# A change to a kernel

A Trainium2 kernel in raw Bass. Each change is traced through the code before it is run; then its result is given, and at the end why.

## The inputs

From the reference program:

~~~python
D_MODEL = 1024
BATCH = 1
SEQ = 256
DEPTH = 1
DEC_BATCH = 8
DEC_SEQ = 4
PAST_LEN = 2048
PAGE_SIZE = 128
H_A = 4
DK_A = 128
DV_A = 128
D_A = H_A * DK_A
DV_TOT_A = H_A * DV_A
HGRN_CHUNK = 64
H_B = 8
HD_B = 64
D_B = H_B * HD_B
LORA_W = 64
LORA_A = 64
LORA_G = 128
RW_START = 2 * D_A + 2 * DV_TOT_A
RW_COLS = 3 * D_B + LORA_W + LORA_A + LORA_G
GATE_START = RW_START + RW_COLS
D_IN = GATE_START + 2 * D_MODEL
N_EXPERTS = 32
TOP_K = 4
D_FF = 1024
SWIGLU_LIMIT = 7.0
SWIGLU_ALPHA = 1.702
MOE_BLOCK = 128
EPS = 1e-6
RWKV_GN_EPS = 64e-5
kernel_name = "hgrn2_rwkv7_gated_moe_decode_step"
_drawn_inputs = setup_inputs
def setup_inputs(seed: int = 0) -> dict:
    key = jax.random.key(seed)
    ks = jax.random.split(key, 32)
    def nrm(k, shape, scale):
        return jax.random.normal(k, shape, jnp.float32) * scale
    return {
        "x_prompt": nrm(ks[0], (BATCH, SEQ, D_MODEL), 1.0),
        "x_sample": nrm(ks[1], (DEC_BATCH, DEC_SEQ, D_MODEL), 1.0),
        "state_hgrn": nrm(ks[2], (DEPTH, DEC_BATCH, H_A, DK_A, DV_A), 0.5),
        "state_rwkv": nrm(ks[3], (DEPTH, DEC_BATCH, H_B, HD_B, HD_B), 0.3),
        "state_shift": nrm(ks[4], (DEPTH, DEC_BATCH, D_MODEL), 1.0),
        "norm1_w": 1.0 + nrm(ks[5], (DEPTH, D_MODEL), 0.02),
        "w_in": nrm(ks[6], (DEPTH, D_MODEL, D_IN), D_MODEL ** -0.5),
        "hgrn_lb_logits": nrm(ks[7], (DEPTH + 1, D_A), 0.5),
        "hgrn_gnorm_w": 1.0 + nrm(ks[8], (DEPTH, DV_A), 0.02),
        "rwkv_mu": jax.random.uniform(ks[9], (DEPTH, RW_COLS), jnp.float32),
        "rwkv_w0": nrm(ks[10], (DEPTH, D_B), 0.5),
        "rwkv_w2": nrm(ks[11], (DEPTH, LORA_W, D_B), 0.5 * LORA_W ** -0.5),
        "rwkv_a0": nrm(ks[12], (DEPTH, D_B), 0.1),
        "rwkv_a2": nrm(ks[13], (DEPTH, LORA_A, D_B), 0.5 * LORA_A ** -0.5),
        "rwkv_g2": nrm(ks[14], (DEPTH, LORA_G, D_B), LORA_G ** -0.5),
        "rwkv_k_k": 0.85 + nrm(ks[15], (DEPTH, D_B), 0.02),
        "rwkv_k_a": 1.0 + nrm(ks[16], (DEPTH, D_B), 0.02),
        "rwkv_r_k": nrm(ks[17], (DEPTH, H_B, HD_B), 0.1),
        "rwkv_ln_w": 1.0 + nrm(ks[18], (DEPTH, D_B), 0.02),
        "rwkv_ln_b": nrm(ks[19], (DEPTH, D_B), 0.02),
        "w_branch_a": nrm(ks[20], (DEPTH, DV_TOT_A, D_MODEL), DV_TOT_A ** -0.5),
        "w_branch_b": nrm(ks[21], (DEPTH, D_B, D_MODEL), D_B ** -0.5),
        "w_out": nrm(ks[22], (DEPTH, D_MODEL, D_MODEL), D_MODEL ** -0.5),
        "norm2_w": 1.0 + nrm(ks[23], (DEPTH, D_MODEL), 0.02),
        "router_w": nrm(ks[24], (DEPTH, D_MODEL, N_EXPERTS), D_MODEL ** -0.5),
        "router_b": nrm(ks[25], (DEPTH, N_EXPERTS), 0.01),
        "expert_w_gu": nrm(ks[26], (DEPTH, N_EXPERTS, D_MODEL, 2 * D_FF), D_MODEL ** -0.5),
        "expert_b_gu": nrm(ks[27], (DEPTH, N_EXPERTS, 2 * D_FF), 0.01),
        "expert_w_down": nrm(ks[28], (DEPTH, N_EXPERTS, D_FF, D_MODEL), D_FF ** -0.5),
        "expert_b_down": nrm(ks[29], (DEPTH, N_EXPERTS, D_MODEL), 0.01),
        "final_norm_w": 1.0 + nrm(ks[30], (D_MODEL,), 0.02),
    }
def setup_inputs(seed=0):
    import zlib
    import numpy as np
    out = dict(_drawn_inputs(seed))
    spreads = {}
    factors = {'rwkv_k_k': 3.53, 'expert_b_gu': 8.0, 'expert_b_down': 8.0, 'final_norm_w': 2.764}
    for name, (base, spread) in spreads.items():
        noise = np.random.default_rng([zlib.crc32(name.encode()), seed]).standard_normal(out[name].shape)
        drawn = base * np.exp(spread * noise) if base else spread * noise
        out[name] = __import__('jax').numpy.asarray(drawn.astype(out[name].dtype))
    for name, factor in factors.items():
        out[name] = (out[name] * factor).astype(out[name].dtype)
    return out
~~~

## The kernel

This version passes the check below. Parts that the changes do not touch are left out, as marked.

~~~python
from contextlib import ExitStack
import concourse.bass as bass
from concourse import mybir
P = 128
F32 = mybir.dt.float32
I32 = mybir.dt.int32
BF16 = mybir.dt.bfloat16
U32 = mybir.dt.uint32
ALU = mybir.AluOpType
ACT = mybir.ActivationFunctionType
AX = mybir.AxisListType
D = 1024
KT = D // P
NP_, NS = 256, 32
NB, TS = 8, 4
NT = NP_ + NS
NX = NT + NB
TILES = [(0, 128), (128, 128), (256, 32)]
# ... lines 19 to 23 left out
FM = 4 * NT
NE, TOPK = 32, 4
DFF = 1024
EPS = 1e-6
# ... lines 28 to 30 left out
SLOTS = 64
# ... lines 32 to 35 left out
RING, CH = 12, 2048
RING_MIX = 4
CPC = 256
N_IN = 23
MIX_CHUNKS = N_IN + 4 + 4
ECH = 12
def bcast(ap, shape):
    return ap.to_broadcast(shape)
def layer_kernel(nc, x_prompt, x_sample, state_hgrn, state_rwkv, state_shift, norm1_w, w_in, hgrn_lb_logits,
# ... lines 45 to 49 left out
    with ctx:
# ... lines 51 to 54 left out
        ring = sb("ring", RING * CH)
        arena = sb("arena", 28392)
# ... lines 57 to 61 left out
        ident = take(128)
# ... lines 63 to 66 left out
        before = take(128)
        ones = take(128)
        head2 = take(2)
        gn_bc = take(128)
# ... lines 71 to 74 left out
        off_lora = at[0]
# ... lines 76 to 92 left out
        fm = [take(FM) for _ in range(12)]
# ... lines 94 to 96 left out
        PL, HR, ZR = scratch[:, 0:5952], scratch[:, 5952:11072], scratch[:, 11072:16384]
# ... lines 98 to 101 left out
        waT = PL[:, 4978:4978 + NT]
        glT = PL[:, 5266:5266 + NT]
        z0, z1 = ZR[:, 0:FM], ZR[:, FM:2 * FM]
        par_rows = scratch[:, 11072 + 3 * D:11072 + 3 * D + 128]
# ... lines 106 to 116 left out
        PM, PQ, phi, Rh = ZR[:, 0:2048], ZR[:, 2048:4096], ZR[:, 4096:4608], ZR[:, 4608:4864]
# ... lines 118 to 121 left out
        bank = [ctx.enter_context(nc.psum_tensor(f"bank{i}", [P, 512], F32)) for i in range(8)]
# ... lines 123 to 128 left out
        epsc = ltake(2)
# ... lines 130 to 135 left out
        rw_sb = fm[9][:, 512:512 + KT * NE]
        tab = fm[11][:, 720:720 + TABS * TW]
        st2 = ltake(96)
        st3 = ltake(24)
# ... lines 140 to 146 stand in the diff
        res2 = fm[0][:, 0:D]
        x2T = xnT[:, 0:KT * NT]
        rt = [off3 + 2 * FM]
        def rtake(n):
            a = arena[:, rt[0]:rt[0] + n]
# ... lines 152 to 171 left out
        sel, gsel = fm[11][:, 0:3 * SLOTS], fm[11][:, 256:256 + 6 * SLOTS]
# ... lines 173 to 176 left out
        def S(name):
            if name not in names:
                names[name] = sem(name)
            return names[name]
        counts = {}
        def done(ins, name):
            ins.then_inc(S(name), 1)
            counts[name] = counts.get(name, 0) + 1
            return counts[name]
        def done_wait(eng, ins, name):
            eng.wait_ge(S(name), done(ins, name))
        ring_loaded = [sem(f"ring_loaded{i}") for i in range(RING_MIX)]
        w_loaded = [sem(f"w_loaded{c}") for c in range(KT)] + ring_loaded
        w_used = sem("w_used")
        v_in = w_in[0].rearrange("(k p) c -> p k c", p=P)
        HGRN0, RW0, GATE0 = 0, 2048, 3840
# ... lines 193 to 199 stand in the diff
            src, k0 = [(ba, 0), (ba, 2), (bb, 0), (bb, 2), (wo, 0), (wo, 2), (wo, 4), (wo, 6)][n]
            return slot.rearrange("p (k c) -> p k c", k=2), src[:, k0:k0 + 2, :]
        v_gu = expert_w_gu[0].rearrange("e (k p) c -> e p k c", p=P)
        v_dn = expert_w_down[0].rearrange("e (k p) c -> e p k c", p=P)
        def w_slot(c):
            s = c + RING_MIX if c < KT else c - KT
            return ring[:, s * CH:(s + 1) * CH]
        def w_load(eng, e, c):
            if c < KT:
                eng.dma_start(w_slot(c), v_gu[bass.ds(e, 1), :, c, :].rearrange("e p c -> (e p) c")).then_inc(w_loaded[c], 16)
            else:
                k = 2 * (c - KT)
                eng.dma_start(w_slot(c).rearrange("p (k c) -> p k c", k=2),
                              v_dn[bass.ds(e, 1), :, k:k + 2, :].rearrange("e p k c -> (e p) k c")).then_inc(w_loaded[c], 16)
        def w_wait(c, i):
            mixer = 0 if c < KT else len(range(c - KT, MIX_CHUNKS, RING_MIX))
            return i * 16 + 16 * (mixer + 1)
        def acc(t, half):
            return bank[2 + 2 * t + half][:, :] if t < 2 else bank[7][NS * half:NS * half + NS, :]
        block = ctx.enter_context(nc.Block())
        def pj_after(n):
# ... lines 221 to 223 left out
        def _(sp):
            for t, (o, n) in enumerate(TILES):
                src = x_prompt[0, o:o + n, :] if t < 2 else x_sample.rearrange("b t d -> (b t) d")
# ... lines 227 to 249 stand in the diff
            for x in (0, 2, 3):
                sp.dma_start(braw[NE * x:NE * x + NE, :], expert_b_gu[0]).then_inc(S("braw_loaded"), 16)
            sp.wait_ge(S("merged"), 8)
            sp.dma_start(bdn, expert_b_down[0]).then_inc(S("bdn_loaded"), 16)
            sp.wait_ge(S("rwp_out"), 16)
            sp.wait_ge(S("ysm_st"), 32)
# ... lines 256 to 262 stand in the diff
            sp.wait_ge(S("blocks"), 1)
            with sp.Fori(0, sp.value_load(nblk[0:1, 1:2], min_val=NE - 1, max_val=TABS - 2)) as i:
                e = sp.value_load(bt[0:1, bass.ds(i + 1, 1)], min_val=0, max_val=NE - 1)
                for c in range(ECH):
                    sp.wait_ge(w_used, i * ECH + (c + 1))
                    w_load(sp, e, c)
            for t, (o, rows) in enumerate(TILES):
                sp.wait_ge(S("xn_done"), 6 + t + 1)
                dst = y_prompt[0, o:o + rows, :] if t < 2 else y_sample.rearrange("b t d -> (b t) d")
                sp.dma_start(dst, xr[0:rows, t, :]).then_inc(S("y_out"), 16)
            sp.wait_ge(S("shift_out"), 32)
            sp.wait_ge(S("hgrn_out"), 32)
            sp.wait_ge(S("rws_out"), 32)
            sp.wait_ge(S("rwp_out"), 16)
            sp.wait_ge(S("y_out"), 48)
        @block.tensor
        def _(pe):
# ... lines 280 to 286 stand in the diff
                    pe.wait_ge(S("shift_loaded"), 16)
                rows = n if t < 2 else NS + NB
                for k in range(KT):
                    b = bank[2 * t + k // 4] if t < 2 else bank[4]
                    c = (k % 4) * 128 if t < 2 else k * 40
                    i = nc.tensor.transpose(b[:, c:c + rows], xn[0:rows, t, k * P:(k + 1) * P], ident[0:rows, 0:rows])
                    if k % 4 == 3 and (t < 2 or k == 7):
                        done(i, "xT_done")
            pe.wait_ge(S("par_loaded"), 16 * 9)
            done(nc.tensor.transpose(bank[5][:, 0:42], par_rows[0:42, :], ident[0:42, 0:42]), "par_T")
            xv = xnT.rearrange("p (k t) -> p k t", k=KT)
            def project(k, n, j, cols):
                slot, _ = mix_chunk(n)
# ... lines 300 to 303 left out
            def bank_free(k):
                if k >= E_BLOCK:
                    pe.wait_ge(S("pj_evac"), max(E_BLOCK, k - 1))
                elif k >= 4:
                    pe.wait_ge(S("pj_evac"), k - 3)
            pe.wait_ge(S("xT_evac"), 5)
            for k in range(22):
                n = k // 2
                if k % 2 == 0:
                    chunk_ready(n)
# ... lines 314 to 319 stand in the diff
                            pe.wait_ge(S("lora_evac"), q - 1)
                        mm(bank[4 + q % 2][:, 0:NT], lora[0:64, q * P:(q + 1) * P], waT[0:64, :], start=True, stop=True)
                        done(mm(bank[6 + q % 2][:, 0:NT], lora[64:128, q * P:(q + 1) * P], waT[64:128, :],
                                start=True, stop=True), "lora_done")
                    for q in range(4):
                        pe.wait_ge(S("ksq"), 1)
                        pe.wait_ge(S("lora_evac"), 3 + min(q, 1))
                        if q >= 2:
                            pe.wait_ge(S("kn_evac"), q - 1)
# ... lines 329 to 331 left out
            for n in range(11, 15):
                chunk_ready(n)
                slot, _ = mix_chunk(n)
                for t, (o, rows) in enumerate(TILES):
                    bank_free(k)
                    for kt in range(KT):
                        i = mm(bank[k % 4][0:rows, 0:CPC], xv[:, kt, o:o + rows], slot[:, kt, :],
                               start=(kt == 0), stop=(kt == KT - 1))
                    done(i, "pj_done")
                    k += 1
                if n == 12:
                    pe.wait_ge(S("bonus_in"), 1)
                    for t, (o, rows) in enumerate(TILES):
                        for q in range(4):
# ... lines 346 to 352 stand in the diff
                    pe.wait_ge(S("smp_in"), 1)
                    srcs = [fm[0], wS, fm[1], fm[9], fm[3], fm[2]]
                    for a, src in enumerate(srcs):
# ... lines 356 to 369 left out
            pe.wait_ge(S("pj_evac"), E_BLOCK)
# ... lines 371 to 457 left out
            for u in range(4):
# ... lines 459 to 484 left out
                for lev in range(4):
                    if lev == 0:
                        pe.wait_ge(S("rw_masked"), 6 * (u + 1))
                    else:
                        pe.wait_ge(S("rw_sq_evac"), 4 * u + lev)
                    src, dst = (PQ[:, 0:1024], PQ[:, 1024:2048])[::1 if lev % 2 else -1]
# ... lines 491 to 502 left out
                    pe.wait_ge(S("rw_sq_evac"), 4 * u + lev + 1)
                    pe.wait_ge(S("rw_X"), 5 * u + lev + 1)
# ... lines 505 to 582 left out
            pe.wait_ge(S("pj_evac"), E_BLOCK + 16)
            for br in range(2):
# ... lines 585 to 591 left out
                for j in range(KT):
# ... lines 593 to 595 left out
                    for kt in range(4):
                        slot, _ = mix_chunk(N_IN + 2 * br + kt // 2)
                        i = mm(bank[n % 2][:, 0:NT], slot[:, kt % 2, j * P:(j + 1) * P],
                               (obT if br else oaT)[:, kt * NT:(kt + 1) * NT], start=(kt == 0), stop=(kt == 3))
                    done(i, "branch")
            pe.wait_ge(S("xr_loaded"), 48)
            pe.wait_ge(S("rwp_end"), 1)
            for t, (o, rows) in enumerate(TILES):
# ... lines 604 to 621 stand in the diff
                for k in range(KT):
                    b, c = (bank[k // 4], (k % 4) * P) if t < 2 else (bank[6], k * NS)
# ... lines 624 to 629 stand in the diff
                for kt in range(KT):
                    i = mm(bank[1][0:rows, t * NE:(t + 1) * NE], x2T[:, kt * NT + o:kt * NT + o + rows],
                           rw_sb[:, kt * NE:(kt + 1) * NE], start=(kt == 0), stop=(kt == KT - 1))
            done(i, "logits")
            pe.wait_ge(S("chosen"), 1)
            for t, (o, rows) in enumerate(TILES):
# ... lines 636 to 667 left out
            with pe.Fori(0, pairs) as i:
                for x in range(2):
# ... lines 670 to 674 left out
                    for c in range(KT):
                        pe.wait_ge(w_loaded[c], i * 32 + (w_wait(c, 0) + 16 * x))
# ... lines 677 to 698 left out
                    for c in range(KT, ECH):
                        pe.wait_ge(w_loaded[c], i * 32 + (w_wait(c, 0) + 16 * x))
                        for kk in range(2):
                            kt = 2 * (c - KT) + kk
                            lhs = actT[:, (kt % 4) * P + SLOTS * (kt // 4):(kt % 4) * P + SLOTS * (kt // 4) + SLOTS]
                            for h in range(2):
                                ins = mm(bank[1][64 * h:64 * h + 64, :], lhs, w_slot(c)[:, kk * D + h * 512:kk * D + (h + 1) * 512],
                                         start=(kt == 0), stop=(kt == KT - 1), skip_group_check=True)
                        ins.then_inc(w_used, 1)
            pe.wait_ge(S("y_evac"), pairs * 4 + 2)
            add()
        @block.scalar
# ... lines 711 to 716 stand in the diff
                done_wait(act, fn(xn[0:n, t, :], xs[0:n, t, :], ACT.Square, accum_out=stat[0:n, t:t + 1]), "act_step")
                act.wait_ge(S("eps"), 1)
                done_wait(act, fn(stat[0:n, 4 + t:5 + t], stat[0:n, t:t + 1], ACT.Ln, scale=1.0 / D, bias=epsc[0:n, 0:1]), "act_step")
                done(fn(stat[0:n, 8 + t:9 + t], stat[0:n, 4 + t:5 + t], ACT.Exp, scale=-0.5), "rstd")
            act.wait_ge(S("xn_done"), 3)
            act.dma_start(shift_p[0], xn[127:128, 1, :]).then_inc(S("shift_out"), 16)
            act.dma_start(shift_s[0], xn[3:NS:4, 2, :]).then_inc(S("shift_out"), 16)
            for e in range(5):
                act.wait_ge(S("xT_done"), e + 1)
                t, k0 = e // 2, 4 * (e % 2)
# ... lines 727 to 737 left out
            for k in range(14):
# ... lines 739 to 742 left out
                es = e[:, 257:297].rearrange("p (b j) -> p b j", j=5)
                fn(e[:, 1:257], b[:, 0:NP_], ACT.Copy)
# ... lines 745 to 753 stand in the diff
                cols = slice(q * NT, (q + 1) * NT)
                if k < 18:
                    fn(fm[10][:, cols], b, ACT.Copy)
                    i = fn(fm[11][:, cols], b, ACT.Exp, scale=-1.0)
                else:
                    i = fn(z0[:, cols], b, ACT.Exp, scale=-1.0)
                done(i, "pj_evac")
            def evac_ig(k):
                act.wait_ge(S("pj_done"), k + 1)
                n, t = 11 + (k - 22) // 3, (k - 22) % 3
                rows, dst = TILES[t][1], (hiT if n < 13 else hgT)
                c = t * 512 + CPC * ((n - 11) % 2)
                done(fn(dst[0:rows, c:c + CPC], bank[k % 4][0:rows, 0:CPC], ACT.Copy), "pj_evac")
            for k in range(14, 18):
                evac_qf(k)
            for q in range(4):
                act.wait_ge(S("lora_done"), q + 1)
# ... lines 771 to 781 stand in the diff
            done(fn(wS.rearrange("p (q t) -> p q t", q=4), fm[3].rearrange("p (q t) -> p q t", q=4)[:, :, NP_:NT], ACT.Exp), "wS_done")
            evac_ig(24)
            act.wait_ge(S("rw_cex"), 1)
            done(fn(fm[3], fm[3], ACT.Exp), "rw_exp")
            done(fn(fm[8], fm[7], ACT.Exp), "rw_exp")
            done(fn(fm[7], fm[7], ACT.Exp, scale=-1.0), "rw_exp")
# ... lines 788 to 811 left out
            for n3, t in enumerate((0, 2, 1)):
                act.wait_ge(S("hg_kT"), n3 + 1)
# ... lines 814 to 818 left out
                act.wait_ge(S("hg_o"), n3 + 1)
                src = bank[5] if t == 2 else bank[2]
                if n3:
                    act.wait_ge(S("hg_o_evac"), n3)
# ... lines 823 to 840 left out
            def oa_factors():
                act.wait_ge(S("pj_evac"), E_BLOCK)
# ... lines 843 to 845 left out
                done_wait(act, i, "act_step")
                for r, t0, t1 in both:
                    i = fn(sgT[r, t0 * 512:t1 * 512], sgT[r, t0 * 512:t1 * 512], ACT.Ln, bias=ones[r, 0:1])
                done_wait(act, i, "act_step")
# ... lines 850 to 853 left out
            def ob_rstd(n3, t):
                r = slice(0, TILES[t][1])
                act.wait_ge(S("ob_var"), n3 + 1)
                done_wait(act, fn(st2[r, 72 + 8 * t:80 + 8 * t], st2[r, 48 + 8 * t:56 + 8 * t], ACT.Ln, scale=1.0 / DB,
                                  bias=epsc[r, 1:2]), "act_step")
                done(fn(st2[r, 72 + 8 * t:80 + 8 * t], st2[r, 72 + 8 * t:80 + 8 * t], ACT.Exp, scale=-0.5), "ob_rstd")
            ya = yaT.rearrange("p (h c) -> p h c", h=4)
            for u in range(4):
# ... lines 862 to 869 left out
                for lev in range(4):
                    act.wait_ge(S("rw_sq"), 4 * u + lev + 1)
                    d0 = 1024 * ((lev + 1) % 2 == 0)
                    for x in range(2):
                        src, dst = bank[4 + x][:, :], PQ[:, d0 + 512 * x:d0 + 512 * (x + 1)]
                        if lev == 3:
                            src, dst = (v.rearrange("p (h c) -> p h c", h=2)[:, :, P:2 * P] for v in (src, dst))
                        i = fn(dst, src, ACT.Copy)
# ... lines 878 to 883 stand in the diff
                done_wait(act, fn(gate[u], gate[u], ACT.Ln, bias=ones[:, 0:1]), "act_step")
                done(fn(gate[u], gate[u], ACT.Exp, scale=-1.0), "sgate")
                if u == 0:
                    oa_factors()
            act.wait_ge(S("rw_end"), 1)
# ... lines 889 to 907 stand in the diff
                    else:
                        for h in range(2):
                            i = fn(res2[r, h * 512:(h + 1) * 512], acc(t, h), ACT.Copy)
                        done_wait(act, i, "act_step")
                        for h in range(2):
                            i = fn(sq2[r, h * 512:(h + 1) * 512], res2[r, h * 512:(h + 1) * 512], ACT.Square, accum_out=st3[r, 4 + h:5 + h])
                    done_wait(act, i, "act_step")
# ... lines 915 to 930 stand in the diff
            fn(wT, bank[0][0:NE, 0:NT], ACT.Copy).then_inc(S("wT_evac"), 1)
            act.wait_ge(S("picked"), 1)
            fn(xT, bank[6][:, :], ACT.Copy).then_inc(S("rows_evac"), 1)
            act.wait_ge(S("blocks"), 1)
            pairs = act.value_load(nblk[0:1, 0:1], min_val=NE // 2, max_val=TABS // 2)
            nc.scalar.preload_act_table_set("sigmoid_and_others")
            with act.Fori(0, pairs) as i:
                for x in range(2):
                    if x == 1:
                        act.wait_ge(S("gt_T"), i + 1)
                        act.wait_ge(S("added"), i + 1)
                        fn(GT, bank[6][:, 0:NT], ACT.Copy).then_inc(S("gt_evac"), 1)
                    act.wait_ge(S("glu_ready"), i * 2 + x + 1)
                    fn(sig, glu, ACT.Sigmoid, scale=ALPHA).then_inc(S("sig_ready"), 1)
                    act.wait_ge(S("picked"), i * 2 + x + 2)
                    fn(xT, bank[6][:, :], ACT.Copy).then_inc(S("rows_evac"), 1)
                    act.wait_ge(S("actT"), i * 2 + x + 1)
                    fn(actT, bank[0][:, :], ACT.Copy).then_inc(S("actT_evac"), 1)
                    act.wait_ge(w_used, i * (2 * ECH) + ECH * (x + 1))
# ... lines 950 to 956 stand in the diff
            def step(ins, name="dve_step"):
                done_wait(dve, ins, name)
            def pc(a, c):
                return a[:, c:c + 1]
            def quarter(a, q):
                return a[:, q * NT:(q + 1) * NT]
# ... lines 963 to 977 left out
            for k in range(14):
                dve.wait_ge(S("pj_evac"), k + 1)
                e = shE[k % 2]
                es = e[:, 257:297].rearrange("p (b j) -> p b j", j=5)
                ds_ = shD[:, NP_:NT].rearrange("p (b j) -> p b j", j=TS)
                dst = quarter(fm[k // 4], k % 4) if k < 12 else (waT, glT)[k - 12]
                v.tensor_tensor(ds_, es[:, :, 0:4], es[:, :, 1:5], ALU.subtract).then_inc(S("shift_d"), 1)
                v.tensor_tensor(shD[:, 0:NP_], e[:, 0:256], e[:, 1:257], ALU.subtract).then_inc(S("shift_d"), 1)
                dve.wait_ge(S("shift_d"), 2 * k + 2)
                v.scalar_tensor_tensor(out=dst[:, NP_:NT].rearrange("p (b j) -> p b j", j=TS), in0=ds_, scalar=pc(par, k),
# ... lines 988 to 996 stand in the diff
            step(i)
# ... lines 998 to 1020 stand in the diff
            step(v.tensor_tensor(fm[1], fm[1], fm[5], ALU.mult))
            dve.wait_ge(S("kn_done"), 4)
            for q in range(4):
                i = v.scalar_tensor_tensor(out=quarter(z1, q), in0=quarter(fm[0], q), scalar=pc(par, 30 + q),
                                           in1=quarter(fm[1], q), op0=ALU.mult, op1=ALU.mult)
# ... lines 1026 to 1030 left out
            def chunk_last(a):
                a4 = a.rearrange("p (q t) -> p q t", q=4)
                return (a4[:, :, 0:NP_].rearrange("p q (c j) -> p q c j", j=C)[:, :, :, C - 1],
                        a4[:, :, NP_:NT].rearrange("p q (c j) -> p q c j", j=TS)[:, :, :, TS - 1])
# ... lines 1035 to 1050 stand in the diff
            def chunks(a):
                a4 = a.rearrange("p (q t) -> p q t", q=4)
                return (a4[:, :, 0:NP_].rearrange("p q (c j) -> p q c j", j=C),
                        a4[:, :, NP_:NT].rearrange("p q (c j) -> p q c j", j=TS))
            for s, (n, mid) in enumerate(((C, C // 2 - 1), (TS, TS // 2 - 1))):
                src, dst = chunks(fm[9])[s], chunks(fm[3])[s]
# ... lines 1057 to 1078 left out
            def hg_mask(n3, t):
                dve.wait_ge(S("hg_scores"), n3 + 1)
# ... lines 1081 to 1125 left out
            def gate_a(t):
                n = TILES[t][1]
                c = slice(t * 512, (t + 1) * 512)
                dve.wait_ge(S("oa_in"), 1)
                step(v.tensor_tensor(hgT[0:n, c], hgT[0:n, c], sgT[0:n, c], ALU.mult))
                step(v.tensor_tensor(heads(hgT, t, n, HA), heads(hgT, t, n, HA), bcast(gn_bc[0:n, :].unsqueeze(1), [n, HA, DA]), ALU.mult))
                for h in range(HA):
                    a = slice(t * 512 + h * DA, t * 512 + (h + 1) * DA)
                    i = v.scalar_tensor_tensor(out=oH[0:n, a], in0=oH[0:n, a], scalar=stat[0:n, 24 + 4 * t + h:25 + 4 * t + h],
                                               in1=hgT[0:n, a], op0=ALU.mult, op1=ALU.mult)
                step(i, "oa_done")
            def center_b(t):
                n = TILES[t][1]
                if t == 2:
                    dve.wait_ge(S("ysm_ld"), 32)
                y = heads(yO, t, n)
                sums, means = st2[0:n, 8 * t:8 * t + 8], st2[0:n, 24 + 8 * t:32 + 8 * t]
                step(v.tensor_reduce(sums, y, AX.X, ALU.add))
                step(v.tensor_scalar(means, sums, 1.0 / DB, None, ALU.mult))
                step(v.tensor_tensor(y, y, bcast(means.unsqueeze(2), [n, HB, DB]), ALU.subtract))
                step(v.tensor_tensor(sqy[0:n, :], yO[0:n, t * 512:(t + 1) * 512], yO[0:n, t * 512:(t + 1) * 512], ALU.mult))
                step(v.tensor_reduce(st2[0:n, 48 + 8 * t:56 + 8 * t], sqy[0:n, :].rearrange("p (h c) -> p h c", h=HB), AX.X, ALU.add),
                     "ob_var")
            def gate_b(n3, t):
                n = TILES[t][1]
                c = slice(t * 512, (t + 1) * 512)
                y, b = heads(yO, t, n), [n, HB, DB]
                vv = heads(vT, t, n)
                dve.wait_ge(S("bonus_evac"), 1)
                step(v.tensor_tensor(vv, vv, bcast(rkb[0:n, 8 * t:8 * t + 8].unsqueeze(2), b), ALU.mult))
                step(v.tensor_tensor(vT[0:n, c], vT[0:n, c], lnb_bc[0:n, :], ALU.add))
                dve.wait_ge(S("ob_rstd"), n3 + 1)
                step(v.tensor_tensor(y, y, bcast(st2[0:n, 72 + 8 * t:80 + 8 * t].unsqueeze(2), b), ALU.mult))
                step(v.tensor_tensor(yO[0:n, c], yO[0:n, c], lnw_bc[0:n, :], ALU.mult))
                step(v.tensor_tensor(yO[0:n, c], yO[0:n, c], vT[0:n, c], ALU.add))
                dve.wait_ge(S("g_evac"), 3)
                step(v.tensor_tensor(yO[0:n, c], yO[0:n, c], gT[0:n, c], ALU.mult), "ob_done")
# ... lines 1163 to 1165 left out
            for u in range(4):
# ... lines 1167 to 1173 left out
                                         bcast(lower.unsqueeze(1), [P, 2, P]), ALU.mult), "rw_masked")
                step(v.tensor_tensor(X4, PM4[:, :, 0:P], bcast(ident.unsqueeze(1), [P, 4, P]), ALU.add), "rw_X")
# ... lines 1176 to 1181 stand in the diff
                dve.wait_ge(S("rw_R"), u + 1)
                rt = fm[6].rearrange("p (q t) -> p q t", q=4)[:, 2 * G:2 * G + 2, 128 * t:128 * t + 128]
# ... lines 1184 to 1197 left out
                                         bcast(gr[:, 2 * G:2 * G + 2, g:g + 1], [P, 2, 64]), ALU.mult), "rw_state")
                dve.wait_ge(S("rw_y"), u + 1)
# ... lines 1200 to 1214 stand in the diff
                dst, sg = mT[:, (n % 8) * NT:(n % 8 + 1) * NT], quarter(gate[n // 4], n % 4)
                if n < 8:
                    step(v.tensor_tensor(dst, bank[n % 2][:, 0:NT], sg, ALU.mult), "br_evac")
                else:
                    step(v.tensor_tensor(btmp, bank[n % 2][:, 0:NT], sg, ALU.mult), "br_evac")
                    step(v.tensor_tensor(dst, dst, btmp, ALU.add), "merged")
            dve.wait_ge(S("norm_loaded"), 32)
            def norm_rows(n, dst):
                for t, (o, rows) in enumerate(TILES):
                    dve.wait_ge(S("rstd"), 3 * n + t + 1)
                    for h in range(2):
                        src = acc(t, h) if t < 2 else res2[0:rows, h * 512:(h + 1) * 512]
# ... lines 1227 to 1300 left out
            def onehot(out, c0, w, slots, weights=None):
                for t, (o, rows) in enumerate(TILES):
                    dst, src, s1 = out[0:rows, t * w + c0:t * w + c0 + SLOTS], ramp[0:rows, 0:SLOTS], slots[0:rows, t:t + 1]
# ... lines 1304 to 1310 left out
            with dve.Fori(0, dve.value_load(nblk[0:1, 0:1], min_val=NE // 2, max_val=TABS // 2)) as i:
# ... lines 1312 to 1319 left out
                for x in range(2):
# ... lines 1321 to 1323 left out
                    onehot(sel, 0, SLOTS, selc).then_inc(S("sel_ready"), 1)
                    dve.wait_ge(S("sel_ready"), i * 2 + x + 2)
                    dve.wait_ge(w_used, i * (2 * ECH) + (ECH * x + KT))
# ... lines 1327 to 1337 left out
                    dve.wait_ge(w_used, i * (2 * ECH) + ECH * (x + 1))
# ... lines 1339 to 1342 left out
        @block.gpsimd
        def _(pool):
# ... lines 1345 to 1365 stand in the diff
            step(g.memset(before, 1.0))
            step(g.memset(eye64, 0.0))
            step(g.memset(ones64, 0.0))
            step(g.memset(head2, 0.0))
            step(g.memset(smask[0:NS, :], 1.0))
            step(g.memset(seqm[0:NS, :], 1.0))
            step(g.memset(scan_mask, 1.0))
# ... lines 1373 to 1379 stand in the diff
                step(g.memset(ones64[64 * x:64 * x + 64, 64 * x:64 * x + 64], 1.0))
                step(g.memset(head2[64 * x:64 * x + 64, x:x + 1], 1.0))
            for c in range(4):
                rr = slice(C * c, C * c + C)
# ... lines 1384 to 1412 left out
            for a in range(6):
                pool.dma_start(smp_dram[:, :, :, a, :].rearrange("h b t c -> (b t) h c"),
                               stm[0:NS, a * 512:(a + 1) * 512].rearrange("p (h c) -> p h c", h=HB)).then_inc(S("smp_st"), 16)
# ... lines 1416 to 1454 left out
            pool.wait_ge(S("kn_done"), 4)
            pool.wait_ge(S("merged"), 8)
# ... lines 1457 to 1494 left out
    for i, shape in enumerate(_OUTS):
# ... lines 1496 to 1499 left out
~~~

## The check

Each version is built for the chip and then run in the instruction-level simulator with its race detector on. The run must end, and the outputs must be finite and agree with the reference within bounds. A version can fail by a data race, a semaphore race, a deadlock, NaN or inf, wrong values, a read of memory that it has not written, or a refusal by the build. The simulator fills memory that was never written with NaN and refuses most reads of bytes that still belong to an earlier tile. The race detector takes semaphore waits and drains, with what follows from them, as order. Queue order serves between TensorE's matmuls and transposes, except in the row-tile case below; on another engine it does not order a compute instruction's write after an earlier compute instruction's read, whatever the distance. It also counts as data races, when nothing orders them, two engines on one PSUM bank and 32-partition quadrant, reads included; two matmuls from different row tiles of one tiling mode into one bank and quadrant; and two Pool instructions in which different Q7 cores both read or both write the same 16 partitions, the cores being counted from each operand's start partition. A wait on an engine's compute instruction covers its earlier compute instructions. Most reads of SBUF or PSUM bytes last written under another tensor's name are refused, padding included.

## Change 1, to the kernel above

~~~diff
--- before.py
+++ after.py
@@ -140,7 +140,7 @@
         gselc, selc = ltake(2 * TW)[:, :], st3[:, 15:18]
         obT = fm[6]
         mT = arena[:, off3 + 7 * FM:off3 + 9 * FM]
-        sqy = PM[:, 512:1024]
+        sqy = arena[:, off_lora + 3 * 512:off_lora + 4 * 512]
         btmp = PQ[:, 0:NT]
         xr = tm[:, 0:3 * D].rearrange("p (t d) -> p t d", t=3)
         x2 = tm[:, 3 * D:6 * D].rearrange("p (t d) -> p t d", t=3)
@@ -193,7 +193,8 @@
         starts = [RW0 + CPC * i for i in range(7)] + [CPC * i for i in range(8)] + [GATE0 + CPC * i for i in range(8)]
         ba, bb, wo = (w.rearrange("(k p) c -> p k c", p=P) for w in (w_branch_a[0], w_branch_b[0], w_out[0]))
         def mix_chunk(n):
-            slot = ring[:, (n % RING_MIX) * CH:(n % RING_MIX + 1) * CH]
+            s = n % RING_MIX if n < N_IN + 6 else n - (N_IN + 6) + RING_MIX
+            slot = ring[:, s * CH:(s + 1) * CH]
             if n < N_IN:
                 return slot.rearrange("p (k c) -> p k c", k=KT), v_in[:, :, starts[n]:starts[n] + CPC]
             n -= N_IN
@@ -227,23 +228,20 @@
                 sp.dma_start(xs[0:n, t, :], src).then_inc(S(f"x_loaded{t}"), 16)
             sp.dma_start(xn[NS:NS + NB, 2, :], state_shift[0]).then_inc(S("shift_loaded"), 16)
             sp.dma_start(norm_bc, norm1_w.partition_broadcast(P)).then_inc(S("norm_loaded"), 16)
-            pre = MIX_CHUNKS - RING_MIX
-            for n in range(MIX_CHUNKS):
-                if n == pre:
+            for n in list(range(N_IN + 4)) + [N_IN + 6, N_IN + 7, N_IN + 4, N_IN + 5]:
+                if n == N_IN + 6:
                     sp.wait_ge(S("oa_done"), 3)
                     for t, (o, rows) in enumerate(TILES):
                         src = x_prompt[0, o:o + rows, :] if t < 2 else x_sample.rearrange("b t d -> (b t) d")
                         sp.dma_start(xr[0:rows, t, :], src).then_inc(S("xr_loaded"), 16)
                     sp.dma_start(norm_bc, norm2_w.partition_broadcast(P)).then_inc(S("norm_loaded"), 16)
                     sp.wait_ge(S("rws_out"), 32)
-                    w_load(sp, 0, 0)
-                    w_load(sp, 0, 1)
-                if n >= RING_MIX:
+                if n >= RING_MIX and n < N_IN + 6:
                     m = n - RING_MIX
                     if m < N_IN:
                         sp.wait_ge(S("pj_done"), pj_after(m))
                     else:
-                        sp.wait_ge(S("branch"), 8 if m < N_IN + 2 else 16)
+                        sp.wait_ge(S("branch"), 8)
                 dst, src = mix_chunk(n)
                 sp.dma_start(dst, src).then_inc(ring_loaded[n % RING_MIX], 16)
             sp.wait_ge(S("ob_var"), 3)
@@ -256,7 +254,7 @@
             for c in range(2, KT):
                 w_load(sp, 0, c)
             sp.wait_ge(S("wo_done"), 3)
-            for c in range(KT, ECH):
+            for c in [0, 1] + list(range(KT, ECH)):
                 w_load(sp, 0, c)
             sp.wait_ge(S("xn_done"), 6)
             sp.dma_start(norm_bc, final_norm_w.partition_broadcast(P)).then_inc(S("norm_loaded"), 16)
@@ -280,7 +278,7 @@
             mm = nc.tensor.matmul
             def chunk_ready(n):
                 pe.wait_ge(ring_loaded[n % RING_MIX], 16 * (n // RING_MIX + 1))
-            pe.wait_ge(S("masks"), 1)
+            pe.wait_ge(S("ident"), 1)
             for t, (o, n) in enumerate(TILES):
                 pe.wait_ge(S("xn_done"), t + 1)
                 if t == 2:
@@ -314,6 +312,7 @@
                 bank_free(k)
                 project(k, n, k % 2, NX if k < 14 else NT)
                 if k == 17:
+                    pe.wait_ge(S("masks"), 1)
                     pe.wait_ge(S("lora_in"), 1)
                     for q in range(4):
                         if q >= 2:
@@ -346,7 +345,7 @@
                             i = mm(bank[6][0:rows, t * 8 + 2 * q:t * 8 + 2 * q + 2], z1[:, q * NT + o:q * NT + o + rows],
                                    head2, start=True, stop=True)
                     done(i, "bonus_done")
-                    pe.wait_ge(S("gl_in"), 1)
+                    pe.wait_ge(S("recip"), 2)
                     for t, (o, rows) in enumerate(TILES):
                         b = bank[(4, 5, 7)[t]]
                         done(mm(b[0:rows, :], glT[:, o:o + rows], g2, start=True, stop=True), "g_done")
@@ -604,18 +603,20 @@
                 for h in range(2):
                     mm(acc(t, h), ident[0:rows, 0:rows], xr[0:rows, t, h * 512:(h + 1) * 512], start=True, stop=False,
                        skip_group_check=True)
-            for kt in range(KT):
-                if kt % 2 == 0:
-                    chunk_ready(N_IN + 4 + kt // 2)
-                slot, _ = mix_chunk(N_IN + 4 + kt // 2)
-                pe.wait_ge(S("merged"), kt + 1)
-                for t, (o, rows) in enumerate(TILES):
+            def w_out_tile(t):
+                o, rows = TILES[t]
+                for kt in range(KT):
+                    if t == 0 and kt % 2 == 0:
+                        chunk_ready(N_IN + 4 + kt // 2)
+                    slot, _ = mix_chunk(N_IN + 4 + kt // 2)
+                    if t == 0:
+                        pe.wait_ge(S("merged"), kt + 1)
                     for h in range(2):
                         i = mm(acc(t, h), mT[:, kt * NT + o:kt * NT + o + rows], slot[:, kt % 2, h * 512:(h + 1) * 512],
                                start=False, stop=True, skip_group_check=True)
-                    if kt == KT - 1:
-                        done(i, "wo_done")
-            for t, (o, rows) in enumerate(TILES):
+                done(i, "wo_done")
+            def x2_T(t):
+                rows = TILES[t][1]
                 pe.wait_ge(S("xn_done"), 3 + t + 1)
                 if t == 1:
                     pe.wait_ge(S("x2T_evac"), 2)
@@ -624,6 +625,12 @@
                     i = nc.tensor.transpose(b[:, c:c + rows], x2[0:rows, t, k * P:(k + 1) * P], ident[0:rows, 0:rows])
                     if k % 4 == 3 and (t < 2 or k == 7):
                         done(i, "x2T")
+            w_out_tile(0)
+            w_out_tile(1)
+            x2_T(0)
+            w_out_tile(2)
+            x2_T(1)
+            x2_T(2)
             pe.wait_ge(S("x2T_evac"), 5)
             pe.wait_ge(S("router_loaded"), 16)
             for t, (o, rows) in enumerate(TILES):
@@ -711,6 +718,14 @@
         def _(act):
             def fn(out, in_, f, **kw):
                 return nc.scalar.activation(out, in_, f, **kw)
+            nc.scalar.preload_act_table_set("natural_log_exp_and_others")
+            r = 0
+            for a in (rwkv_mu[0], rwkv_w0[0], rwkv_a0[0], rwkv_k_k[0], rwkv_k_a[0], None, hgrn_lb_logits[0], hgrn_lb_logits[1]):
+                src = rwkv_r_k[0].rearrange("(q h) n -> q (h n)", q=4) if a is None else a.rearrange("(r p) -> r p", p=P)
+                n = src.shape[0]
+                act.dma_start(par_rows[r:r + n, :], src).then_inc(S("par_loaded"), 16)
+                r += n
+            act.dma_start(gn_bc, hgrn_gnorm_w.partition_broadcast(P)).then_inc(S("par_loaded"), 16)
             xv = xnT.rearrange("p (k t) -> p k t", k=KT)
             for t, (o, n) in enumerate(TILES):
                 act.wait_ge(S(f"x_loaded{t}"), 16)
@@ -745,9 +760,15 @@
                 fn(es[:, :, 1:5], b[:, NP_:NT].rearrange("p (b j) -> p b j", j=TS), ACT.Copy)
                 done(fn(es[:, :, 0:1], b[:, NT:NX].rearrange("p (b j) -> p b j", j=1), ACT.Copy), "pj_evac")
             act.wait_ge(S("shift_done"), 13)
-            done(fn(waT[0:64, :], waT[0:64, :], ACT.Exp, scale=2.0), "th_exp")
+            act.wait_ge(S("masks"), 1)
+            def recip(a):
+                done_wait(act, fn(a, a, ACT.Ln, bias=ones[0:a.shape[0], 0:1]), "act_step")
+                done(fn(a, a, ACT.Exp, scale=-1.0), "recip")
+            done_wait(act, fn(waT[0:64, :], waT[0:64, :], ACT.Exp, scale=2.0), "act_step")
+            recip(waT[0:64, :])
             act.wait_ge(S("shift_done"), 14)
-            done(fn(glT, glT, ACT.Exp, scale=-1.0), "gl_exp")
+            done_wait(act, fn(glT, glT, ACT.Exp, scale=-1.0), "act_step")
+            recip(glT)
             def evac_qf(k):
                 act.wait_ge(S("pj_done"), k + 1)
                 b, q = bank[k % 4][:, 0:NT], (k - 14) % 4
@@ -771,11 +792,20 @@
                 cols = slice(q * NT, (q + 1) * NT)
                 fn(fm[3][:, cols], bank[4 + q % 2][:, 0:NT], ACT.Exp, scale=-1.0, bias=npar[:, 14 + q:15 + q])
                 done(fn(fm[4][:, cols], bank[6 + q % 2][:, 0:NT], ACT.Exp, scale=-1.0, bias=npar[:, 18 + q:19 + q]), "lora_evac")
-            for q in range(4):
-                act.wait_ge(S("kn_done"), q + 1)
-                done(fn(fm[5][:, q * NT:(q + 1) * NT], bank[4 + q % 2][:, 0:NT], ACT.Sqrt), "kn_evac")
-            for k in range(18, 22):
+            act.wait_ge(S("lora_evac"), 4)
+            recip(fm[3])
+            act.wait_ge(S("kn_evac"), 4)
+            done_wait(act, fn(fm[5], fm[5], ACT.Ln), "act_step")
+            done(fn(fm[5], fm[5], ACT.Exp, scale=-0.5), "kn_rs")
+            for k in range(18, 20):
                 evac_qf(k)
+            recip(fm[4])
+            act.wait_ge(S("pj_evac"), 18)
+            recip(fm[11])
+            for k in range(20, 22):
+                evac_qf(k)
+            act.wait_ge(S("pj_evac"), 22)
+            recip(z0)
             for k in range(22, 24):
                 evac_ig(k)
             act.wait_ge(S("rw_logw"), 1)
@@ -878,6 +908,8 @@
                     done(i, "rw_sq_evac")
                     if lev < 3:
                         gate_evac()
+                    if u >= 2 and lev == 1:
+                        ob_rstd(u - 2, (0, 2)[u - 2])
                 act.wait_ge(S("rw_WT"), u + 1)
                 done(fn(wta, bank[6][:, :], ACT.Copy), "rw_WT_evac")
                 act.wait_ge(S("pj_evac"), E_BLOCK + 4 * (u + 1))
@@ -889,19 +921,17 @@
             done_wait(act, fn(PM[0:64, 0:512], bank[4][0:64, :], ACT.Copy), "rwp_end")
             act.dma_start(rwkv_p[0, 0].rearrange("h v k -> v h k"), PM[0:64, 0:512].rearrange("p (h k) -> p h k", h=HB))\
                .then_inc(S("rwp_out"), 16)
-            for n3, t in enumerate((0, 2, 1)):
-                ob_rstd(n3, t)
             def evac_T(br, dst):
                 for t, (o, rows) in enumerate(TILES):
                     act.wait_ge(S("gated_T"), 3 * br + t + 1)
                     done(fn(dst.rearrange("p (q t) -> p q t", q=4)[:, :, o:o + rows],
                             bank[5 + t].rearrange("p (q t) -> p q t", q=4)[:, :, 0:rows], ACT.Copy), "gated_T_evac")
             evac_T(0, oaT)
+            ob_rstd(2, 1)
             evac_T(1, obT)
-            def residual_norm(ready):
-                for t, (o, rows) in enumerate(TILES):
-                    ready(t)
-                    r = slice(0, rows)
+            def residual_norm(*tiles):
+                for t in tiles:
+                    r = slice(0, TILES[t][1])
                     if t < 2:
                         for h in range(2):
                             i = fn(sq2[r, h * 512:(h + 1) * 512], acc(t, h), ACT.Square, accum_out=st3[r, 2 * t + h:2 * t + h + 1])
@@ -915,16 +945,21 @@
                     done_wait(act, fn(st3[r, 6 + t:7 + t], st3[r, 2 * t:2 * t + 1], ACT.Identity, bias=st3[r, 2 * t + 1:2 * t + 2]), "act_step")
                     done_wait(act, fn(st3[r, 9 + t:10 + t], st3[r, 6 + t:7 + t], ACT.Ln, scale=1.0 / D, bias=epsc[r, 0:1]), "act_step")
                     done(fn(st3[r, 12 + t:13 + t], st3[r, 9 + t:10 + t], ACT.Exp, scale=-0.5), "rstd")
-            residual_norm(lambda t: act.wait_ge(S("wo_done"), t + 1))
             x2v = x2T.rearrange("p (k t) -> p k t", k=KT)
-            for e in range(5):
-                act.wait_ge(S("x2T"), e + 1)
-                t, k0 = e // 2, 4 * (e % 2)
-                if e < 4:
-                    i = fn(x2v[:, k0:k0 + 4, 128 * t:128 * t + 128], bank[e % 2].rearrange("p (k t) -> p k t", k=4), ACT.Copy)
-                else:
-                    i = fn(x2v[:, :, NP_:NT], bank[6][:, 0:KT * NS].rearrange("p (k t) -> p k t", k=KT), ACT.Copy)
-                done(i, "x2T_evac")
+            def x2_evac(t):
+                for k0 in (0, 4) if t < 2 else (0,):
+                    act.wait_ge(S("x2T"), 2 * t + k0 // 4 + 1)
+                    if t < 2:
+                        i = fn(x2v[:, k0:k0 + 4, 128 * t:128 * t + 128], bank[k0 // 4].rearrange("p (k t) -> p k t", k=4), ACT.Copy)
+                    else:
+                        i = fn(x2v[:, :, NP_:NT], bank[6][:, 0:KT * NS].rearrange("p (k t) -> p k t", k=KT), ACT.Copy)
+                    done(i, "x2T_evac")
+            for t in range(3):
+                act.wait_ge(S("wo_done"), t + 1)
+                residual_norm(t)
+                if t:
+                    x2_evac(t - 1)
+            x2_evac(2)
             act.wait_ge(S("gk_in"), 1)
             done(fn(gk, gk, ACT.Exp), "gk_exp")
             act.wait_ge(S("wT"), 1)
@@ -950,7 +985,7 @@
                     fn(yo[64 * x:64 * x + 64, 0:512], bank[1][0:64, :], ACT.Copy).then_inc(S("y_evac"), 1)
             nc.scalar.preload_act_table_set("natural_log_exp_and_others")
             act.wait_ge(S("added"), pairs + 1)
-            residual_norm(lambda t: None)
+            residual_norm(0, 1, 2)
         @block.vector
         def _(dve):
             v = nc.vector
@@ -988,9 +1023,7 @@
                                        in1=es[:, :, 1:5], op0=ALU.mult, op1=ALU.add)
                 step(v.scalar_tensor_tensor(out=dst[:, 0:NP_], in0=shD[:, 0:NP_], scalar=pc(par, k), in1=e[:, 1:257],
                                             op0=ALU.mult, op1=ALU.add), "shift_done")
-            dve.wait_ge(S("th_exp"), 1)
-            step(v.tensor_scalar(waT[0:64, :], waT[0:64, :], 1.0, None, ALU.add))
-            step(v.reciprocal(waT[0:64, :], waT[0:64, :]))
+            dve.wait_ge(S("recip"), 1)
             step(v.tensor_scalar(waT[0:64, :], waT[0:64, :], -2.0, 1.0, ALU.mult, ALU.add), "lora_in")
             for q in range(4):
                 i = v.tensor_scalar(quarter(fm[9], q), quarter(fm[1], q), pc(par, 22 + q), None, ALU.mult)
@@ -998,23 +1031,18 @@
             dve.wait_ge(S("xT_done"), 5)
             dve.wait_ge(S("shift_out"), 32)
             step(v.tensor_tensor(z1, fm[9], fm[9], ALU.mult), "ksq")
-            dve.wait_ge(S("gl_exp"), 1)
-            step(v.tensor_scalar(glT, glT, 1.0, None, ALU.add))
-            step(v.reciprocal(glT, glT), "gl_in")
-            dve.wait_ge(S("lora_evac"), 4)
+            for q in range(4):
+                dve.wait_ge(S("kn_done"), q + 1)
+                step(v.tensor_scalar(quarter(fm[5], q), bank[4 + q % 2][:, 0:NT], 1e-24, None, ALU.max), "kn_evac")
+            dve.wait_ge(S("recip"), 3)
             dve.wait_ge(S("masks"), 1)
-            step(v.tensor_scalar(fm[3], fm[3], 1.0, None, ALU.add))
-            step(v.reciprocal(fm[3], fm[3]))
             step(v.tensor_scalar(fm[3], fm[3], W_SCALE, None, ALU.mult), "rw_logw")
             step(v.tensor_tensor_scan(fm[7], scan_mask, fm[3], 0.0, ALU.mult, ALU.add))
             dve.wait_ge(S("wS_done"), 1)
             step(v.tensor_tensor(fm[3], fm[7], fm[3], ALU.subtract), "rw_cex")
-            step(v.tensor_scalar(fm[4], fm[4], 1.0, None, ALU.add))
-            step(v.reciprocal(fm[4], fm[4]))
-            dve.wait_ge(S("kn_evac"), 4)
-            step(v.tensor_scalar(fm[5], fm[5], 1e-12, None, ALU.max))
-            step(v.reciprocal(fm[5], fm[5]))
+            dve.wait_ge(S("kn_rs"), 1)
             step(v.tensor_tensor(fm[9], fm[9], fm[5], ALU.mult))
+            dve.wait_ge(S("recip"), 4)
             for q in range(4):
                 i = v.tensor_scalar(quarter(fm[5], q), quarter(fm[4], q), pc(par, 26 + q), pc(omka, q), ALU.mult, ALU.add)
             step(i)
@@ -1035,16 +1063,13 @@
             step(v.tensor_copy(gamR.rearrange("p (q c) -> p q c", q=4), chunk_last(fm[8])[0]))
             step(v.tensor_tensor(fm[8], fm[1], fm[7], ALU.mult))
             step(v.tensor_tensor(fm[7], fm[3], fm[7], ALU.mult))
-            dve.wait_ge(S("pj_evac"), 22)
-            step(v.tensor_scalar(z0, z0, 1.0, None, ALU.add))
-            step(v.reciprocal(z0, z0))
+            dve.wait_ge(S("recip"), 6)
             for q in range(4):
                 i = v.tensor_scalar(quarter(z0, q), quarter(z0, q), pc(omlb, q), pc(lb, q), ALU.mult, ALU.add)
             step(i)
             dve.wait_ge(S("smp_T"), 6)
             step(v.tensor_scalar(fm[4], z0, -1.0, 1.0, ALU.mult, ALU.add), "hg_f")
-            step(v.tensor_scalar(fm[11], fm[11], 1.0, None, ALU.add))
-            step(v.reciprocal(fm[11], fm[11]))
+            dve.wait_ge(S("recip"), 5)
             step(v.tensor_tensor(fm[10], fm[10], fm[11], ALU.mult))
             dve.wait_ge(S("hg_log"), 1)
             step(v.tensor_tensor_scan(fm[9], scan_mask, fm[3], 0.0, ALU.mult, ALU.add))
@@ -1176,6 +1201,12 @@
                 for lev in range(4):
                     dve.wait_ge(S("rw_XQ"), 4 * u + lev + 1)
                     step(v.tensor_tensor(Xm, Xm, bank[6][:, :], ALU.add), "rw_X")
+                    if u == 1 and lev < 3:
+                        gate_a(lev)
+                    if u >= 2 and lev == 0:
+                        center_b((0, 2)[u - 2])
+                    if u >= 2 and lev == 1:
+                        gate_b(u - 2, (0, 2)[u - 2])
                 dve.wait_ge(S("rw_Y1"), u + 1)
                 step(v.tensor_copy(yaT.rearrange("p (h c) -> p h c", h=4)[:, :, 0:64],
                                    bank[7][:, 0:256].rearrange("p (h c) -> p h c", h=4)), "rw_Y1_evac")
@@ -1200,15 +1231,8 @@
                 y4 = yO[:, t * 512 + 256 * G:t * 512 + 256 * (G + 1)].rearrange("p (a b c) -> p a b c", a=2, b=2)
                 v.tensor_copy(y4[:, :, 0, :], bank[2][:, 0:P].rearrange("p (a c) -> p a c", a=2))
                 step(v.tensor_copy(y4[:, :, 1, :], bank[3][:, 0:P].rearrange("p (a c) -> p a c", a=2)), "rw_y_evac")
-                if u == 1:
-                    gate_a(0)
-                if u == 2:
-                    gate_a(1)
-                    gate_a(2)
-            for n3, t in enumerate((0, 2, 1)):
-                center_b(t)
-            for n3, t in enumerate((0, 2, 1)):
-                gate_b(n3, t)
+            center_b(1)
+            gate_b(2, 1)
             for n in range(16):
                 dve.wait_ge(S("branch"), n + 1)
                 dve.wait_ge(S("sgate"), n // 4 + 1)
@@ -1345,21 +1369,16 @@
             g = nc.gpsimd
             def step(ins, name="pool_step"):
                 done_wait(pool, ins, name)
-            r = 0
-            for a in (rwkv_mu[0], rwkv_w0[0], rwkv_a0[0], rwkv_k_k[0], rwkv_k_a[0], None, hgrn_lb_logits[0], hgrn_lb_logits[1]):
-                src = rwkv_r_k[0].rearrange("(q h) n -> q (h n)", q=4) if a is None else a.rearrange("(r p) -> r p", p=P)
-                n = src.shape[0]
-                pool.dma_start(par_rows[r:r + n, :], src).then_inc(S("par_loaded"), 16)
-                r += n
-            pool.dma_start(gn_bc, hgrn_gnorm_w.partition_broadcast(P)).then_inc(S("par_loaded"), 16)
+            step(g.memset(epsc[:, 0:1], EPS), "eps")
+            step(g.memset(ident, 0.0))
+            step(g.affine_select(out=ident, in_=ident, compare_op=ALU.not_equal, fill=1.0, base=0, pattern=[[-1, P]],
+                                 channel_multiplier=1), "ident")
             pool.dma_start(lora[0:64, :], rwkv_w2[0]).then_inc(S("const_loaded"), 16)
             pool.dma_start(lora[64:128, :], rwkv_a2[0]).then_inc(S("const_loaded"), 16)
             pool.dma_start(g2, rwkv_g2[0]).then_inc(S("const_loaded"), 16)
             pool.dma_start(lnw_bc, rwkv_ln_w.partition_broadcast(P)).then_inc(S("const_loaded"), 16)
             pool.dma_start(lnb_bc, rwkv_ln_b.partition_broadcast(P)).then_inc(S("const_loaded"), 16)
             pool.dma_start(rb_bc, router_b.partition_broadcast(P)).then_inc(S("const_loaded"), 16)
-            step(g.memset(epsc[:, 0:1], EPS), "eps")
-            step(g.memset(ident, 0.0))
             step(g.memset(ones, 1.0))
             step(g.memset(mask4, 0.0))
             step(g.memset(lower, 0.0))
@@ -1373,7 +1392,6 @@
             def sel(out, op, base, pattern, mult, fill):
                 return g.affine_select(out=out, in_=out, compare_op=op, fill=fill, base=base, pattern=pattern,
                                        channel_multiplier=mult)
-            step(sel(ident, ALU.not_equal, 0, [[-1, P]], 1, 1.0))
             step(sel(before, ALU.is_gt, 0, [[1, P]], -1, 0.0))
             for x in range(2):
                 step(sel(eye64[64 * x:64 * x + 64, :], ALU.not_equal, 0, [[-1, 64]], 1, 1.0))
~~~

### Trace

**Step 1. Hunks, in order.**
- `sqy` moves from `PM` to the arena at `off_lora+1536`.
- `mix_chunk`: chunks 29 and 30 move from slots 1 and 2 to slots 4 and 5.
- SP loop: order is 0..26, 29, 30, 27, 28. The `branch` 16 wait goes, and `w_load` of 0 and 1 moves behind `wo_done` 3.
- PE: `ident` replaces the early `masks` wait, `masks` moves to k == 17, and `gl_in` becomes `recip` 2.
- PE: w_out runs tile by tile, with `x2_T` interleaved.
- ACT: issues the nine `par_loaded` DMAs, computes reciprocals as Ln then Exp, and runs `ob_rstd` at u = 2, 3. Its residual norm and x2 evacuation interleave.
- - DVE: loses the reciprocals in these hunks, evacuates kn from banks 4 and 5, and runs `gate_a`, `center_b`, `gate_b` inside levels, except `center_b(1)` and `gate_b(2, 1)`.
- Pool: `eps` and `ident` come first.

**Step 2. `sqy`.** The old place lies in `PM`, live in the u loop. The new one is behind `off_lora`, in lines left out. Which constant lies there is not shown, so nothing is claimed.

**Step 3. Slots for 29 and 30.** n = 29: `s = 29 - 29 + 4 = 4`; n = 30: s = 5. A slot is 2048 columns, and slot 5 ends at 12288 of 24576, in bounds. `w_slot(0)` and `w_slot(1)` name the same bytes. Their loads used to be issued behind the same `oa_done` 3 and `rws_out` 32, so the bytes are claimed at the same point as before. The expert loads now follow `wo_done` 3, after PE has read both chunks in all tiles. The storage reuse closes there.

**Step 4. Slots for 27 and 28.** m = 23 and 24, slots 3 and 0, last held chunks 23 and 24, which br = 0 reads. `branch` 8 covers both. SP cannot block PE here: br = 0 needs only 23 and 24, br = 1 needs 25 and 26, all issued earlier.

**Step 5. Counts of the ring semaphores.** Every load still increments `ring_loaded[n % RING_MIX]`, and the PE wait is `16 * (n // RING_MIX + 1)`.
- First trip: chunk 1, value 16.
- Middle trip: chunk 13, value 64.
- Last trips on index 1: chunk 25 waits for 112, chunk 29 for 128. Index 2: chunk 26 for 112, chunk 30 for 128.
- Index 3 ends at 112 and index 0 at 128, which agrees with `w_wait` (8, 8, 8, 7 mixer loads).

Totals are right. Can the 112 be met by the wrong load?

**Step 6. Follow it.** In the old loop chunk 29 was issued after `branch` 16. Those matmuls come after PE's `ring_loaded[1] >= 112`, so chunk 25 had landed and been read. The new condition `if n >= RING_MIX and n < N_IN + 6` skips all waits for 29 and 30. SP now runs:
- n = 25: waits `pj_done` for chunk 21, issues a DMA with +16 on `ring_loaded[1]`.
- n = 26: waits for chunk 22, issues with +16 on `ring_loaded[2]`.
- n = 29: waits `oa_done` 3 and `rws_out` 32, issues +16 on `ring_loaded[1]`.
- n = 30: issues +16 on `ring_loaded[2]`.

Does `oa_done` 3 imply chunk 25 landed? It comes from `gate_a(0..2)` in u == 1, while chunk 25 is first consumed by `mix_chunk(N_IN + 2 * br + kt // 2)` with br = 1, after all four u. It does not. `rws_out` counts the two stores of the sample RWKV state. Their issue is left out, but the old code needed them before wo chunks, and no printed line ties them to branch b's weights. SP itself never waits on `ring_loaded`. `pj_done` of chunks 21 and 22 orders slot reuse only, not the landing of the new load.

So the loads of 25 and 29 can both be in flight on one semaphore at 96. PE waits for 112, and sixteen increments drawn from both loads meet it. The Trainium skill's DMA page says exactly this: with two DMAs in flight on one semaphore, early engine completions of the later one can fill the count, and completion is not FIFO per issuing engine. PE could then read slot 1 before chunk 25 is whole. Index 2 repeats it with chunks 26 and 30.

**Step 7. `masks` and `ident`.** PE's early transposes need only `ident`, which has its own completion count now. ACT waits for `masks` before using `ones`. PE waits at k == 17, before `ones64` and `head2`. ACT's DMAs total 9 × 16, matching `par_loaded`.

**Step 8. Reciprocal chain.** ACT's `recip` counts: waT 1, glT 2, fm[3] 3, fm[4] 4, fm[11] 5, z0 6. The DVE waits 1, 3, 4, 6, 5 match these, and PE's 2 covers glT. exp(-ln(1+a)) equals 1/(1+a). For kn, max(s, 1e-24) then power -1/2 equals 1/max(sqrt(s), 1e-12). DVE reads bank 4 + q % 2 after `kn_done` q+1, and PE reuses it after `kn_evac` q-1. The later g matmuls in banks 4 and 5 follow `bonus_in`, which DVE issues after its four evacuations.

**Step 9. u loop.** At u = 2, DVE finishes level 0 and runs `center_b(0)`. ACT at level 1 takes `ob_var` 1, then gives `ob_rstd` 1, which `gate_b(0, 0)` needs after its level 1 add. PE needs neither for level 1, so no cycle shows. Tile 2 at u = 3 needs `ysm_ld` 32, whose issuer is left out.

**Step 10. w_out.** Tiles 0 and 1 use banks 2 to 5, tile 2 bank 7, and `x2_T(0)` banks 0 and 1. `x2_T(0)` needs `xn_done` 4, which comes from `wo_done` 1 and the norm. `x2_T(1)` needs `x2T_evac` 2, given by ACT after `residual_norm(1)`, whose `wo_done` 2 precedes it. ACT's tile 2 needs `wo_done` 3, issued before `x2_T(1)`. The order runs without a cycle, and each logits read follows `x2T_evac` 5.

**Step 11. Weighing.** The unguarded pair on `ring_loaded[1]`, and again on `[2]`, stands on printed lines and does not depend on values. Any data race on slots 1 or 2 follows from that ambiguous wait. The remaining doubt is an ordering through the unseen issue of `rws_out`. The forecast is a semaphore race at PE's wait for chunk 25.

Verdict before the run: it fails with a semaphore race (chance of passing: 14 in 100).

### Result

The version failed with a semaphore race.

~~~text
SemaphoreRace: PE (I-1857) waits for semaphore $101 ring_loaded1 >= 112, which can be met by SP (I-104) (incremented it to 112) and also by SP (I-113) (incremented it to 128): on hardware the wait may pass after either.
~~~

## Trying a fix

Step 6 found it: PE's I-1857 waits for `ring_loaded1` at 112, meant for chunk 25 (SP I-104), while chunk 29 (I-113, to 128) is unguarded. Index 2 repeats this with chunks 26 and 30. SP must see 112 on each index before issuing 29 and 30.

~~~diff
--- before.py
+++ after.py
@@ -243,4 +243,6 @@
                     else:
                         sp.wait_ge(S("branch"), 8)
+                elif n >= N_IN + 6:
+                    sp.wait_ge(ring_loaded[n % RING_MIX], 16 * (n // RING_MIX))
                 dst, src = mix_chunk(n)
                 sp.dma_start(dst, src).then_inc(ring_loaded[n % RING_MIX], 16)
~~~

For 29 and 30 the new wait is 16 * 7 = 112, so each later increment follows those that PE counts. Chunks 25 and 26 were issued earlier and need no later SP work, so no cycle arises. Chunks 27 and 28 keep `branch` 8, and all totals stay. The remaining risk is a fault hidden behind this one, chiefly `sqy` over an unseen constant, or the new placement of `gate_b`. A pass is more likely than not. Chance of passing: 77 in 100.

The patched version passed the check.

The pass confirms that the two waits on SP cure the fault: chunks 25 and 26 have landed before 29 and 30 are issued. The patched version was not run on a chip. "SP must see 112" is too strong, since separate semaphores for 29 and 30, with the counts adjusted, would also serve. Given up is the overlap of loads 25 and 29, and of 26 and 30. The early order and slots 4 and 5 stay.

## Why change 1 failed

The deciding rule: a wait for a count is unambiguous where an increment it did not count is ordered after the wait, or after the increments it counted. The message applies it; the Trainium skill's DMA page gives the chip's reason. A chip could read slot 1 before chunk 25 is whole; not run. Before the change, `branch` 16 held chunk 29 back until PE had passed its wait for chunk 25, and chunk 30 likewise for 26.

The trace in hindsight. The forecast was right. Step 6 decided it, by tracing SP from n = 25 to n = 29 and finding no wait that depends on chunk 25 having landed. The totals of step 5 hold. Step 6 left a doubt over where the `rws_out` stores are issued; the result settles that they do not supply the missing order. Step 2 on `sqy` and step 9 on `ysm_ld` stopped at left-out lines; the patched version keeps both, so the check accepts them. Step 8's claim that DVE signals `bonus_in` after its four evacuations also rests on lines left out.

To carry over. When DMA loads that share a semaphore are reordered or lose a wait, look for a wait that counts an earlier load but not a later one. Check that the later load is issued only after that wait has passed, or after the counted loads are known to have landed, for instance by a wait of the issuer itself; otherwise give it a semaphore of its own. A wait that counts both loads needs no such order. A free destination slot and correct totals do not show this.
